# Engine assignment of the subtractions in the MLP's operand refill and in the first block's activation sums

A Trainium2 kernel in Tile, reviewed for correctness before it was run.

## The reference

~~~python
import math
import jax
import jax.numpy as jnp
from jax import lax
import numpy as np
D_MODEL = 1024
BATCH = 1
SEQ = 1024
DEPTH = 1
MEM_LEN = 256
MIX_W = 512
N_BRANCH = 3
S5_GROUP_CH = 16
S5_GROUPS = MIX_W // S5_GROUP_CH
S5_STATE = 64
GLA_HEADS = 4
GLA_DK = 64
GLA_DV = 128
GLA_GATE_RANK = 16
GLA_TAU = 16.0
GLA_CHUNK = 64
ATT_GROUPS = ((128, 1), (512, 4), (2048, 16))
ATT_HEADS_PER_GROUP = 4
N_ATT_HEADS = ATT_HEADS_PER_GROUP * len(ATT_GROUPS)
ATT_HEAD_DIM = MIX_W // ATT_HEADS_PER_GROUP
ATT_BLOCK = 128
ALIBI_MAX_EXP = 8.0
X_HEADS = 4
X_HEAD_DIM = D_MODEL // X_HEADS
D_FF = 4 * D_MODEL
RMS_EPS = 1e-6
PROJ_WIDTHS = (MIX_W,
               GLA_HEADS * GLA_DK,
               GLA_HEADS * GLA_DK,
               GLA_HEADS * GLA_DV,
               GLA_GATE_RANK,
               GLA_HEADS * GLA_DV,
               N_ATT_HEADS * ATT_HEAD_DIM,
               N_ATT_HEADS * ATT_HEAD_DIM,
               N_ATT_HEADS * ATT_HEAD_DIM,
               N_BRANCH * D_MODEL)
D_IN = sum(PROJ_WIDTHS)
kernel_name = 'hybrid_s5_gla_dilated_block'
def rms_norm(x, gain):
    xf = x.astype(jnp.float32)
    y = xf * lax.rsqrt(jnp.mean(xf * xf, axis=-1, keepdims=True) + RMS_EPS)
    return (y * gain.astype(jnp.float32)).astype(x.dtype)
def alibi_slopes(n):
    return 2.0 ** (-ALIBI_MAX_EXP * jnp.arange(1, n + 1, dtype=jnp.float32) / n)
def s5_branch(u, a_re, a_im, log_step, b_re, b_im, c_re, c_im, d_skip, w_glu, b_glu):
    f32 = jnp.float32
    bsz, seq, _ = u.shape
    uf = u.astype(f32)
    lam = lax.complex(a_re.astype(f32), a_im.astype(f32))
    step = jnp.exp(log_step.astype(f32))[:, None]
    lam_bar = jnp.exp(lam * step)
    b_bar = ((lam_bar - 1.0) / lam)[:, :, None] * lax.complex(b_re.astype(f32), b_im.astype(f32))
    ug = uf.reshape(bsz, seq, S5_GROUPS, S5_GROUP_CH).astype(jnp.complex64)
    bu = jnp.einsum('gpc,bsgc->bsgp', b_bar, ug)
    a_seq = jnp.broadcast_to(lam_bar, (1, seq) + lam_bar.shape)
    def combine(left, right):
        a_l, b_l = left
        a_r, b_r = right
        return a_r * a_l, a_r * b_l + b_r
    _, states = lax.associative_scan(combine, (a_seq, bu), axis=1)
    c_mat = lax.complex(c_re.astype(f32), c_im.astype(f32))
    y = jnp.einsum('gcp,bsgp->bsgc', c_mat, states).real.reshape(bsz, seq, MIX_W)
    y = y + d_skip.astype(f32) * uf
    g = jax.nn.gelu(y)
    return (g * jax.nn.sigmoid(g @ w_glu.astype(f32) + b_glu.astype(f32))).astype(u.dtype)
def gla_chunked(q, k, v, log_a):
    bsz, seq, nh, dk = q.shape
    dv = v.shape[-1]
    nc = seq // GLA_CHUNK
    def chunks(t):
        return t.reshape(bsz, nc, GLA_CHUNK, nh, t.shape[-1]).transpose(1, 0, 3, 2, 4)
    causal = jnp.tril(jnp.ones((GLA_CHUNK, GLA_CHUNK), dtype=bool))
    def step(state, inp):
        qc, kc, vc, lac = inp
        b = jnp.cumsum(lac, axis=2)
        inter = jnp.einsum('bhcd,bhde->bhce', qc * jnp.exp(b), state)
        diff = b[:, :, :, None, :] - b[:, :, None, :, :]
        decay = jnp.exp(jnp.where(causal[:, :, None], diff, -jnp.inf))
        scores = jnp.einsum('bhijd,bhjd->bhij', qc[:, :, :, None, :] * decay, kc)
        intra = jnp.einsum('bhij,bhje->bhie', scores, vc)
        b_end = b[:, :, -1:, :]
        new_state = jnp.exp(b_end[:, :, 0, :])[..., None] * state + jnp.einsum('bhjd,bhje->bhde', kc * jnp.exp(b_end - b), vc)
        return new_state, inter + intra
    state0 = jnp.zeros((bsz, nh, dk, dv), jnp.float32)
    _, out = lax.scan(step, state0, (chunks(q), chunks(k), chunks(v), chunks(log_a)))
    return out.transpose(1, 0, 3, 2, 4).reshape(bsz, seq, nh, dv)
def gla_branch(q, k, v, g_lr, r, w_gate, b_gate, g_out):
    f32 = jnp.float32
    bsz, seq, _ = q.shape
    qh = q.astype(f32).reshape(bsz, seq, GLA_HEADS, GLA_DK) * GLA_DK ** -0.5
    kh = k.astype(f32).reshape(bsz, seq, GLA_HEADS, GLA_DK)
    vh = v.astype(f32).reshape(bsz, seq, GLA_HEADS, GLA_DV)
    log_a = jax.nn.log_sigmoid(g_lr.astype(f32) @ w_gate.astype(f32) + b_gate.astype(f32)) / GLA_TAU
    log_a = log_a.reshape(bsz, seq, GLA_HEADS, GLA_DK)
    o = rms_norm(gla_chunked(qh, kh, vh, log_a), g_out)
    return (o.reshape(bsz, seq, MIX_W) * jax.nn.silu(r.astype(f32))).astype(q.dtype)
def dilated_window_attention(q, k, v, slopes, window, dilation):
    bsz, seq, hg, dh = q.shape
    sub_len = seq // dilation
    n_blk = -(-sub_len // ATT_BLOCK)
    pad_len = n_blk * ATT_BLOCK
    steps = window // dilation
    def to_sub(t):
        t = t.reshape(bsz, sub_len, dilation, hg, dh).transpose(0, 2, 1, 3, 4).reshape(bsz * dilation, sub_len, hg, dh)
        return jnp.pad(t, ((0, 0), (0, pad_len - sub_len), (0, 0), (0, 0)))
    def kv_blocks(t):
        tp = jnp.pad(t, ((0, 0), (ATT_BLOCK, 0), (0, 0), (0, 0)))
        prev = tp[:, :pad_len].reshape(-1, n_blk, ATT_BLOCK, hg, dh)
        cur = tp[:, ATT_BLOCK:].reshape(-1, n_blk, ATT_BLOCK, hg, dh)
        return jnp.concatenate([prev, cur], axis=2)
    qb = to_sub(q).reshape(-1, n_blk, ATT_BLOCK, hg, dh)
    kb = kv_blocks(to_sub(k))
    vb = kv_blocks(to_sub(v))
    scores = jnp.einsum('rnqhd,rnkhd->rnhqk', qb, kb) * dh ** -0.5
    blk = jnp.arange(n_blk)[:, None] * ATT_BLOCK
    q_pos = blk + jnp.arange(ATT_BLOCK)[None, :]
    k_pos = blk - ATT_BLOCK + jnp.arange(2 * ATT_BLOCK)[None, :]
    dist = q_pos[:, :, None] - k_pos[:, None, :]
    valid = (dist >= 0) & (dist <= steps) & (k_pos[:, None, :] >= 0)
    bias = -slopes[None, :, None, None] * (dilation * dist).astype(jnp.float32)[:, None]
    logits = jnp.where(valid[:, None], scores + bias, -jnp.inf)
    lse = jax.nn.logsumexp(logits, axis=-1)
    probs = jnp.exp(logits - lse[..., None])
    out = jnp.einsum('rnhqk,rnkhd->rnqhd', probs, vb).reshape(bsz, dilation, pad_len, hg, dh)[:, :, :sub_len]
    out = out.transpose(0, 2, 1, 3, 4).reshape(bsz, seq, hg, dh)
    lse = lse.transpose(0, 1, 3, 2).reshape(bsz, dilation, pad_len, hg)[:, :, :sub_len]
    lse = lse.transpose(0, 2, 1, 3).reshape(bsz, seq, hg)
    return out, lse
def dilated_branch(q, k, v):
    f32 = jnp.float32
    bsz, seq, _ = q.shape
    qh = q.astype(f32).reshape(bsz, seq, N_ATT_HEADS, ATT_HEAD_DIM)
    kh = k.astype(f32).reshape(bsz, seq, N_ATT_HEADS, ATT_HEAD_DIM)
    vh = v.astype(f32).reshape(bsz, seq, N_ATT_HEADS, ATT_HEAD_DIM)
    slopes = alibi_slopes(N_ATT_HEADS)
    outs, lses = [], []
    for g, (window, dilation) in enumerate(ATT_GROUPS):
        hs = slice(g * ATT_HEADS_PER_GROUP, (g + 1) * ATT_HEADS_PER_GROUP)
        o, lse = dilated_window_attention(qh[:, :, hs], kh[:, :, hs], vh[:, :, hs], slopes[hs], window, dilation)
        outs.append(o)
        lses.append(lse)
    outs = jnp.stack(outs, axis=2)
    weights = jax.nn.softmax(jnp.stack(lses, axis=2), axis=2)
    return jnp.sum(weights[..., None] * outs, axis=2).reshape(bsz, seq, MIX_W).astype(q.dtype)
def cross_attention(h, mem_n, w_q, w_kv, w_o):
    bsz, seq, _ = h.shape
    q = (h @ w_q).reshape(bsz, seq, X_HEADS, X_HEAD_DIM)
    k, v = jnp.split(mem_n @ w_kv, 2, axis=-1)
    k = k.reshape(bsz, MEM_LEN, X_HEADS, X_HEAD_DIM)
    v = v.reshape(bsz, MEM_LEN, X_HEADS, X_HEAD_DIM)
    scores = jnp.einsum('bshd,bmhd->bhsm', q, k).astype(jnp.float32) * X_HEAD_DIM ** -0.5
    probs = jax.nn.softmax(scores, axis=-1).astype(v.dtype)
    o = jnp.einsum('bhsm,bmhd->bshd', probs, v).reshape(bsz, seq, D_MODEL)
    return o @ w_o
def squared_relu_mlp(h, w_up, w_down):
    return jnp.square(jax.nn.relu(h @ w_up)) @ w_down
def setup_inputs(seed: int = 0) -> dict:
    key = jax.random.key(seed)
    ks = jax.random.split(key, 32)
    f32 = jnp.float32
    def nrm(k, shape, scale):
        return jax.random.normal(k, shape, f32) * scale
    def gain(k, shape):
        return 1.0 + 0.01 * jax.random.normal(k, shape, f32)
    return {
        'x': nrm(ks[0], (BATCH, SEQ, D_MODEL), 1.0),
        'mem': nrm(ks[1], (BATCH, MEM_LEN, D_MODEL), 1.0),
        'g_mix': gain(ks[2], (DEPTH, D_MODEL)),
        'w_in': nrm(ks[3], (DEPTH, D_MODEL, D_IN), D_MODEL ** -0.5),
        's5_a_re': -0.5 + nrm(ks[4], (DEPTH, S5_GROUPS, S5_STATE), 0.01),
        's5_a_im': math.pi * jnp.arange(S5_STATE, dtype=f32)[None, None, :] + nrm(ks[5], (DEPTH, S5_GROUPS, S5_STATE), 0.01),
        's5_log_step': jax.random.uniform(ks[6], (DEPTH, S5_GROUPS), f32, math.log(1e-3), math.log(1e-1)),
        's5_b_re': nrm(ks[7], (DEPTH, S5_GROUPS, S5_STATE, S5_GROUP_CH), (2 * S5_GROUP_CH) ** -0.5),
        's5_b_im': nrm(ks[8], (DEPTH, S5_GROUPS, S5_STATE, S5_GROUP_CH), (2 * S5_GROUP_CH) ** -0.5),
        's5_c_re': nrm(ks[9], (DEPTH, S5_GROUPS, S5_GROUP_CH, S5_STATE), S5_STATE ** -0.25),
        's5_c_im': nrm(ks[10], (DEPTH, S5_GROUPS, S5_GROUP_CH, S5_STATE), S5_STATE ** -0.25),
        's5_d': nrm(ks[11], (DEPTH, MIX_W), 1.0),
        'w_glu': nrm(ks[12], (DEPTH, MIX_W, MIX_W), MIX_W ** -0.5),
        'b_glu': nrm(ks[13], (DEPTH, MIX_W), 0.01),
        'w_gla_gate': nrm(ks[14], (DEPTH, GLA_GATE_RANK, GLA_HEADS * GLA_DK), GLA_GATE_RANK ** -0.5),
        'b_gla_gate': nrm(ks[15], (DEPTH, GLA_HEADS * GLA_DK), 0.01),
        'g_gla_out': gain(ks[16], (DEPTH, GLA_DV)),
        'w_branch': nrm(ks[17], (DEPTH, N_BRANCH, MIX_W, D_MODEL), MIX_W ** -0.5),
        'w_out': nrm(ks[18], (DEPTH, D_MODEL, D_MODEL), D_MODEL ** -0.5),
        'g_mem': gain(ks[19], (D_MODEL,)),
        'g_cross': gain(ks[20], (DEPTH, D_MODEL)),
        'w_xq': nrm(ks[21], (DEPTH, D_MODEL, D_MODEL), D_MODEL ** -0.5),
        'w_xkv': nrm(ks[22], (DEPTH, D_MODEL, 2 * D_MODEL), D_MODEL ** -0.5),
        'w_xo': nrm(ks[23], (DEPTH, D_MODEL, D_MODEL), D_MODEL ** -0.5),
        'g_mlp': gain(ks[24], (DEPTH, D_MODEL)),
        'w_up': nrm(ks[25], (DEPTH, D_MODEL, D_FF), D_MODEL ** -0.5),
        'w_down': nrm(ks[26], (DEPTH, D_FF, D_MODEL), D_FF ** -0.5),
        'g_final': gain(ks[27], (D_MODEL,)),
    }
def reference(x, mem, g_mix, w_in, s5_a_re, s5_a_im, s5_log_step, s5_b_re, s5_b_im, s5_c_re, s5_c_im, s5_d,
              w_glu, b_glu, w_gla_gate, b_gla_gate, g_gla_out, w_branch, w_out, g_mem, g_cross, w_xq, w_xkv,
              w_xo, g_mlp, w_up, w_down, g_final):
    bsz, seq, _ = x.shape
    mem_n = rms_norm(mem, g_mem)
    split_points = [int(p) for p in np.cumsum(PROJ_WIDTHS)[:-1]]
    for l in range(DEPTH):
        h = rms_norm(x, g_mix[l])
        (u_s5, q_gla, k_gla, v_gla, lr_gla, r_gla, q_att, k_att, v_att, gate_logits) = jnp.split(h @ w_in[l], split_points, axis=-1)
        y_a = s5_branch(u_s5, s5_a_re[l], s5_a_im[l], s5_log_step[l], s5_b_re[l], s5_b_im[l], s5_c_re[l], s5_c_im[l],
                        s5_d[l], w_glu[l], b_glu[l])
        y_b = gla_branch(q_gla, k_gla, v_gla, lr_gla, r_gla, w_gla_gate[l], b_gla_gate[l], g_gla_out[l])
        y_c = dilated_branch(q_att, k_att, v_att)
        branches = jnp.stack([y_a, y_b, y_c], axis=2)
        gates = jax.nn.sigmoid(gate_logits.reshape(bsz, seq, N_BRANCH, D_MODEL))
        merged = jnp.sum(gates * jnp.einsum('bsnc,ncd->bsnd', branches, w_branch[l]), axis=2)
        x = x + merged @ w_out[l]
        x = x + cross_attention(rms_norm(x, g_cross[l]), mem_n, w_xq[l], w_xkv[l], w_xo[l])
        x = x + squared_relu_mlp(rms_norm(x, g_mlp[l]), w_up[l], w_down[l])
    return rms_norm(x, g_final)
_drawn_inputs = setup_inputs
def setup_inputs(seed=0):
    import zlib
    import numpy as np
    out = dict(_drawn_inputs(seed))
    spreads = {}
    factors = {'g_mix': 7.238,
     's5_a_re': 64.0,
     'b_glu': 64.0,
     'b_gla_gate': 8.0,
     'g_gla_out': 8.0,
     'g_mem': 8.0,
     'g_cross': 8.0,
     'g_mlp': 36.762,
     'g_final': 38.744,
     's5_b_re': 2.961,
     's5_b_im': 2.891,
     's5_c_re': 3.052,
     's5_c_im': 2.79}
    for name, (base, spread) in spreads.items():
        noise = np.random.default_rng([zlib.crc32(name.encode()), seed]).standard_normal(out[name].shape)
        drawn = base * np.exp(spread * noise) if base else spread * noise
        out[name] = jnp.asarray(drawn.astype(out[name].dtype))
    for name, factor in factors.items():
        out[name] = (out[name] * factor).astype(out[name].dtype)
    return out
~~~

## The kernel before

This version passed the check below.

Parts that the change does not touch are left out, as marked.

~~~python
import math
from contextlib import ExitStack
import numpy as np
import concourse.bass as bass
import concourse.tile as tile
from concourse import mybir
F32 = mybir.dt.float32
F32R = mybir.dt.float32r
U8 = mybir.dt.uint8
AF = mybir.ActivationFunctionType
ALU = mybir.AluOpType
AX = mybir.AxisListType
PSUM = bass.MemoryType.PSUM
DRAM = bass.MemoryType.DRAM
P = 128
D = 1024
SEQ = 1024
NT = SEQ // P
KD = D // P
FF = 4096
MEM = 256
EPS = 1e-6
C_U, C_GQ, C_GK, C_GV, C_LR, C_AQ, C_AK, C_AV, C_GT = 0, 512, 768, 1024, 1536, 2064, 3600, 5136, 6672
LEVELS = (64, 32, 16, 8, 4, 2, 1)
DIL = (1, 4, 8)
L5 = 8
NCH = SEQ // L5
MW = 5
NI = 6
N_WARM = 14
GV_AT = 1
DEF2 = 4
LOOK = 3
A_S, A_2, A_K, B_K, M_K, H0_S, E_K = 2, 1, 6, 1, 4, 4, 7
OUT = (NT, P, KD, P)
NWAIT = 2
S5_SAVED = {"GTr": [4, 128], "GTi": [4, 128], "CLr": [576], "CLi": [576], "Tz": [8, 128], "ctab": [516], "stab": [516]}
MAGIC = 12582912.0
PI2 = (6.28125, 0.0019350051879882812, 2 * math.pi - 6.28125 - 0.0019350051879882812)
PI_IN = float(np.nextafter(np.float32(math.pi), np.float32(0)))
RATE = {"s5prep": 0.5, "s5a": 1.05, "gprep": 0.7, "gla": 1.0, "s5b": 1.0, "att": 0.75, "merge": 0.75, "tail": 1.5, "loadx": 0.1, "cross": 1.9, "cross2": 2.0, "norm1": 0.8, "norm2": 1.8, "roots": 1.0, "fin": 1.6, "yb": 0.8, "combine": 0.6, "combine2": 1.2, "refill": 1.0}
GLA_PRE = (0, 2, 4, 6, 8)
GLA_L0 = 4
GLA_SP = 2
GLA_LV = (0, 2, 4, 6)
GLA_OUT = (0, 2, 4, 5, 7, 9)
GLA_O1 = 4
GLA_PER = 16
GATES_EARLY = [(1, j) for j in range(4)] + [(0, j) for j in range(4)] + [(2, 0)]
# ... lines 50 to 70 left out
def body(tc, I, out):
    nc = tc.nc
    PE, V, S, G, SP = nc.tensor, nc.vector, nc.scalar, nc.gpsimd, nc.sync
    es = ExitStack()
    uid = [0]
    def T(pool, shape, tag, dt=F32, bufs=None):
        uid[0] += 1
        return pool.tile(shape, dt, tag=tag, name=f"{tag}_{uid[0]}", bufs=bufs)
    def pool(name, **kw):
        return tc.tile_pool(name=name, bufs=1, **kw)
# ... lines 81 to 88 left out
    pm = es.enter_context(tc.tile_pool(name="pm", bufs=3, space=PSUM))
    pq = es.enter_context(tc.tile_pool(name="pq", bufs=5, space=PSUM))
    dr = es.enter_context(tc.tile_pool(name="dr", bufs=1, space=DRAM))
# ... lines 92 to 100 left out
    def add(o, a, b, eng=None):
        return tt(eng or V, o, a, b, ALU.add)
    def sub(o, a, b, eng=None):
        return tt(eng or V, o, a, b, ALU.subtract)
    def ts(o, a, s1, op0, s2=None, op1=None, eng=None):
# ... lines 106 to 113 left out
    def split(hi, lo, src):
        S.copy(hi, src)
        sub(lo, src, f(hi))
    def mm(o, l, r, start=True, stop=True, on_top=False):
        PE.matmul(o, l, r, start=start, stop=stop, skip_group_check=on_top)
# ... lines 119 to 133 left out
    RSB = T(cst, [P, SEQ], "RSB")
    RSC = T(cst, [P, 8], "RSC")
# ... lines 136 to 148 left out
    H = [a.rearrange("p (k n) -> p k n", k=KD) for a in (A_hi, A_lo)]
# ... lines 150 to 159 left out
    SUMS = {ORD0: (), ORD: ((5, -2), (6, -1), (7, 1), (3, 5))}
    QUARTER = {1: (0, 0), 2: (1, 0), 4: (1, 1), 8: (0, 1)}
# ... lines 162 to 196 left out
    NB = FF // 256
# ... lines 198 to 207 left out
    HB = 1056
    class Stream:
# ... lines 210 to 255 left out
        def flush(self):
            while self.behind:
                self.behind.pop(0)()
        def tick(self):
            if self.todo:
                late, self.behind = self.behind, []
                hi, lo, q, n, g, nk = self.todo.pop(0)
                raw = self.raw[0][:, q % 2 * n:q % 2 * n + n]
                if g is None:
                    S.copy(hi, raw)
                    self.behind.append(lambda: sub(lo, raw, f(hi)))
                else:
                    for k in range(nk):
# ... lines 269 to 274 left out
                if q % 2:
                    self.raw.pop(0)
                    self.behind.append(self.load)
                for fn in late:
# ... lines 279 to 286 left out
        def quarter(self, i, half, m):
            if i not in self.rows:
                self.rows[i] = [self.raw.pop(0), self.raw.pop(0)]
                self.left[i] = [4, 4] if gains[i] == ORD else [2, 2]
            return self.rows[i][half][:, :4 * 256].rearrange("p (k c) -> p k c", k=4)[:, :, m * P:(m + 1) * P]
# ... lines 292 to 296 left out
        def tick7(self):
            if self.n_lo < self.n_hi:
                n = self.n_lo
                self.n_lo += 1
                hi, lo, src = self.parts[n]
                sub(lo, src, f(hi))
                i, x = self.queue7[n]
                if x in QUARTER:
# ... lines 305 to 324 left out
            else:
                if len(self.held) > 3:
                    if self.n_lo <= self.queue7.index(self.held[0]):
                        return
                    self.held.pop(0)
                out = T(*(ev, [P, 512], "e3") if self.n_sum % 2 else (self.pool7, [P, 512], "s7"), bufs=2).rearrange("p (k c) -> p k c", k=4)
                self.n_sum += 1
                self.held.append((i, 3 if x == 6 else x))
            self.sum_queue.pop(0)
            if x == 5:
                add(out, self.quarter(i, 0, 1), self.quarter(i, 1, 1), eng=G)
            elif x == 6:
                sub(out, self.sums[i, 5], self.quarter(i, 0, 0), eng=G)
            elif x == 7:
                sub(out, self.quarter(i, 0, 0), self.quarter(i, 0, 1), eng=G)
            else:
                sub(out, self.quarter(i, 1, 0), out, eng=G)
            self.sums[i, x] = out
            self.used(i, *{5: (0, 1), 6: (0,), 7: (0,), 3: (1,)}[x])
# ... lines 344 to 355 left out
        def end(self):
            self.parts.pop(self.done)
            self.done += 1
            if self.todo:
                self.tick()
        def next(self, ahead=True):
# ... lines 362 to 369 left out
            if ahead:
                self.begin(i + 1)
            hi, lo, k, c = self.hl.pop(i)
            return [x[:, :k * c].rearrange("p (k c) -> p k c", k=k) for x in (hi, lo)]
    ws = Stream()
    clock = [0.0, 0]
    TICK = 1280.0
# ... lines 377 to 379 left out
    def flush():
        while late:
            late.pop(0)[1]()
    def spend(ns):
        clock[0] += ns
        while clock[0] >= TICK:
            clock[0] -= TICK
            clock[1] += 1
            while late and late[0][0] <= clock[1]:
                late.pop(0)[1]()
            if clock[1] % 2 == 0:
                ws.tick()
# ... lines 392 to 411 left out
    SCN = 1.0 / 32
# ... lines 413 to 467 left out
    LR = T(gin, [P, NT, 16], "LR")
# ... lines 469 to 485 left out
    def s5a(p, prm):
        N = 16
# ... lines 488 to 531 left out
        mul(x2, m1, aim)
        sub(ci, x1, x2)
        mul(ci, ci, dn)
        yield
        tmp1, tmp2 = T(p, [P, N, 4], "pw1"), T(p, [P, N, 4], "pw2")
        def cmul(dst, a, b, n):
# ... lines 538 to 540 left out
            bi = PWi[:, :, s2:s2 + 1].to_broadcast(w)
            t1, t2 = tmp1[:, :, :n], tmp2[:, :, :n]
            mul(t1, PWr[:, :, s1], br)
            mul(t2, PWi[:, :, s1], bi)
            sub(PWr[:, :, d], t1, t2)
            mul(t1, PWr[:, :, s1], bi)
            mul(t2, PWi[:, :, s1], br)
            add(PWi[:, :, d], t1, t2)
        cmul((2, 3), (1, 2), 1, 1)
        cmul((3, 5), (1, 3), 2, 2)
        cmul((5, 9), (1, 5), 4, 4)
        yield
        Wr, Wi = T(p, [P, N, 16], "Wr"), T(p, [P, N, 16], "Wi")
        t1 = T(p, [P, N, 16], "wt1")
        w = [P, N, 16]
        crb, cib = cr.unsqueeze(2).to_broadcast(w), ci.unsqueeze(2).to_broadcast(w)
        mul(Wr, Br, crb)
        mul(t1, Bi, cib)
        sub(Wr, Wr, t1)
        mul(Wi, Bi, crb)
        mul(t1, Br, cib)
        add(Wi, Wi, t1)
        yield
        Bdr, Bdi = T(p, [P, N, 32], "Bdr"), T(p, [P, N, 32], "Bdi")
# ... lines 565 to 571 left out
        for _ in range(3):
            mul(r2c, rc, rc)
            mul(r2s, rs, rs)
            sub(r2c, r2c, r2s)
            mul(r2s, rc, rs)
            V.tensor_copy(rc, r2c)
# ... lines 578 to 582 left out
        for qd in range(4):
# ... lines 584 to 593 left out
            yield
            sub(Gr, Gr, gt)
            gt = T(p, [P, 4, L5, 16], "ct", bufs=2)
            lamB(Gi, PWr, Wi, V)
# ... lines 598 to 618 left out
            yield
            sub(CLr, CLr, ct)
            ct = T(p, [P, 4, 9, 16], "ct", bufs=2)
            lamC(CLi, PWr, Ci, V)
# ... lines 623 to 649 left out
            while n < NCH:
# ... lines 651 to 654 left out
                mul(x1[:, :, :n], stab[:, :, a], bs)
                sub(ctab[:, :, d], ctab[:, :, d], x1[:, :, :n])
                mul(stab[:, :, d], ctab[:, :, a], bs)
                mul(x1[:, :, :n], stab[:, :, a], bc)
# ... lines 659 to 733 left out
    HALVES = [(0, 512), (512, 1024)]
    THIRDS = [(0, 512), (512, 768), (768, 1024)]
# ... lines 736 to 796 left out
    def s5b(p, GH):
# ... lines 798 to 815 left out
        for qd in range(4):
# ... lines 817 to 819 left out
            SS = []
# ... lines 821 to 838 left out
            mul(Vi, Si, c1)
            sub(Vi, Vi, vb)
            yield
            load(qd + 1, ("GTr", "GTi"))
# ... lines 843 to 857 left out
            yield
            sub(Xr[:, :, 1:], Xr[:, :, 1:], va[:, :, :m])
            yield
            add(Xi[:, :, 1:], Xi[:, :, 1:], vb[:, :, :m])
# ... lines 862 to 864 left out
            CL = [cur[n].rearrange("p (a b) -> p a b", a=4) for n in ("CLr", "CLi")]
# ... lines 866 to 884 left out
    def gla_prep(p, B):
        LRT = [T(ev, [16, 512], "e1", bufs=2) for q in range(2)]
# ... lines 887 to 894 left out
        for i in range(len(seq) + 2):
            if i >= 2:
                q, hp = seq[i - 2]
                la, e = zs.pop(i - 2)
                stt(la, la, 0.0, e, ALU.min, ALU.subtract)
                for t in range(4):
# ... lines 901 to 925 left out
    def gla(p, B, GQ, GK, GV):
# ... lines 927 to 930 left out
        def tpair(tp, base):
# ... lines 932 to 936 left out
            def e0():
# ... lines 938 to 941 left out
                bb = b.rearrange("p h (t n) -> p h t n", n=P)
                sub(s["Ke"].rearrange("p h (t n) -> p h t n", n=P), bb[:, :, :, P - 1:P].to_broadcast([P, 2, 2, P]), bb)
                mul(s["dp"], q_, k_, eng=G)
            def e1():
# ... lines 946 to 968 left out
            def level(li, Hh, l0):
# ... lines 970 to 972 left out
                def ea():
                    E = r["E"] = T(p, [P, 2, 256], "E", bufs=2)
                    ev_ = r["ev"] = E.rearrange("p h (b x n) -> p h b x n", x=2, n=Hh)
                    ref = bv[:, :, :, 0, Hh - 1:Hh].to_broadcast([P, 2, nb, Hh])
                    sub(ev_[:, :, :, 1, :], bv[:, :, :, 1, :], ref, eng=G)
                    sub(ev_[:, :, :, 0, :], ref, bv[:, :, :, 0, :])
                    act(E, E, AF.Exp, scale=1.0 / 16)
                def eb():
                    E = r["E"]
# ... lines 982 to 1054 left out
        for tp in range(4):
            tpair(tp, tp * GLA_PER)
        ev_list.sort(key=lambda e: (e[0], e[1]))
        now = 0
        for tick, _, fn in ev_list:
# ... lines 1060 to 1075 left out
    GQ = T(gin, [P, 2, SEQ], "GQ")
    GK = T(gin, [P, 2, SEQ], "GK")
    GV = T(gin, [P, NT, 512], "GV")
    GB = T(gin, [P, 2, SEQ], "B")
# ... lines 1080 to 1095 left out
    def p2():
# ... lines 1097 to 1101 left out
        GH = state["GH"] = [T(ghp, [P, 4, SEQ], f"GH{x}", F32R) for x in range(2)]
# ... lines 1103 to 1111 left out
    GH = state["GH"]
    ypool, close_y = open_pool("yy")
    YA = [T(ypool, [P, 4, SEQ], f"YA{x}", F32R) for x in range(2)]
# ... lines 1115 to 1129 left out
    def branches(jobs, lgbuf):
# ... lines 1131 to 1144 left out
        for i, ((n, j, Y, src, dst, before), fi, h) in enumerate(seq):
# ... lines 1146 to 1150 left out
            fetch_m(i + 1)
            lg = lgs.pop(i)
            act(lg, lg, AF.Sigmoid)
            ps = mtile([P, 512])
            gemm(ps, both(lambda x, k: w[x][:, k, fi * P:(fi + 1) * P]),
                 both(lambda x, k: Y[x][:, k, h * 512:(h + 1) * 512]), 4)
            dst(fi, h, ps, lg, ms.pop(i, None))
    def lg01(i):
        return T(ypool, [P, 512], "lg") if i % 3 == 2 else T(ev, [P, 512], "e3", bufs=2)
# ... lines 1160 to 1182 left out
    def att(ip, g, h, q, k, v, O, st):
        d = DIL[g]
        two = g < 2
        bw = 256 if two else 128
        bias = biases.pop(0)
        sub_b = {0: 8, 1: 2, 2: 1}[g]
        units = [(h, b) for b in range(8)]
# ... lines 1190 to 1216 left out
        def stC(h, b):
            pt, kb, n = res.pop((h, b))
            if b % 4 == 0:
                oacc[0] = qtile([P, 512])
# ... lines 1221 to 1242 left out
    def merge(ip, O):
        Q = S if ip else SP
# ... lines 1245 to 1247 left out
        for g in range(3):
            d = DIL[g]
            L = T(opool, [16, 2, P], f"L{g}")
# ... lines 1251 to 1262 left out
        N = [16, P]
# ... lines 1264 to 1275 left out
        for g in range(3):
            sub(nn(nm[g], g), nn(mn, g), nv(g, 0))
            act(nm[g], nm[g], AF.Exp)
            yield
# ... lines 1280 to 1305 left out
        for u, (h, c) in enumerate(units):
            if u + 3 < len(units):
                wload(u + 3)
            wb = wbs.pop(u)
            sl = slice(c * 256, (c + 1) * 256)
            ya = T(ev, [P, 2, 256], "e2", bufs=2)
# ... lines 1312 to 1322 left out
    QS = -(float(P) ** -0.5)
# ... lines 1324 to 1348 left out
    for ip in range(2):
        Os_prev, Os = Os, []
        for g in range(3):
# ... lines 1352 to 1385 left out
            O = T(o0pool if g == 0 else opool, [P, 2, SEQ], f"O{g}", bufs=2 if g == 0 else 1)
# ... lines 1387 to 1398 left out
    def p4():
# ... lines 1400 to 1409 left out
        YC = state["YC"] = [T(yp, [P, 4, SEQ], f"YC{x}", F32R) for x in range(2)]
# ... lines 1411 to 1443 left out
    KT = [T(kvpool, [P, 4, MEM], f"kv{x}") for x in range(2)]
    VM = [T(kvpool, [P, D], f"kv{2 + x}") for x in range(2)]
    mpool, close_m = open_pool("mem")
    T(mpool, [P, 8], "pad")
    MT = [T(mpool, [P, KD, MEM], f"MT{x}", F32R) for x in range(2)]
    SSM = T(mpool, [P, MEM], "SSM")
    RSM = T(mpool, [P, MEM], "RSM")
    RCM = T(mpool, [P, 2], "RCM")
# ... lines 1452 to 1507 left out
    for j in range(4):
        tm(ws.next(), lambda t, ps: cps(VM[t][:, 256 * j:256 * (j + 1)], ps, RCM[:, t:t + 1]),
           lambda x, k, t: MT[x][:, k, t * P:(t + 1) * P], nt=2)
    close_m()
    for x in sd_n1:
        sides.finish(x)
    cpool, close_c = open_pool("crs")
    T(cpool, [P, 8], "pad")
    QX = [T(cpool, [P, 8, 512], f"qx{x}") for x in range(2)]
    OX = []
    SC = 1.0 / 16
    cross = {"done": 0}
    def cross_attention():
        units = [(p, h) for p in range(4) for h in range(4)]
        KS = [a[:, :8 * MEM].rearrange("p (k m) -> p k m", k=8) for a in (A_hi, A_lo)]
        VS = [a[:, 8 * MEM:16 * MEM].rearrange("p (t d) -> p t d", t=2) for a in (A_hi, A_lo)]
        qs, sc, pr_, pt_, po_ = {}, {}, {}, {}, {}
        prs = None
        def ksplit(h):
            split(*(x[:, 2 * h:2 * h + 2, :] for x in KS), KT[h // 2][:, 2 * (h % 2):2 * (h % 2) + 2, :])
        def vsplit(n):
            t, c = n % 2, slice(n // 2 * 512, n // 2 * 512 + 512)
            split(*(x[:, t, c] for x in VS), VM[t][:, c])
        def qsplit(u):
            if u >= len(units):
                return
            p, h = units[u]
            t = T(kvpool, [P, 2, 2, MEM], f"kv{u % 3}", F32R)
            hi, lo = t[:, 0], t[:, 1]
            q = QX[p // 2][:, 2 * h:2 * h + 2, p % 2 * 256:(p % 2 + 1) * 256]
            S.copy(hi, q)
            sub(lo, q, f(hi), eng=G)
            qs[u] = (hi, lo)
        def cA(u):
            p, h = units[u]
            qh, ql = qs.pop(u)
            ps = qtile([P, 2, MEM])
            for t in range(2):
                for i in range(2):
                    a = slice(t * P, (t + 1) * P)
                    kh, kl = (x[:, 2 * h + i, :] for x in KS)
                    mm(ps[:, t, :], qh[:, i, a], kh, start=(i == 0), stop=False)
                    mm(ps[:, t, :], qh[:, i, a], kl, start=False, stop=False)
                    mm(ps[:, t, :], ql[:, i, a], kh, start=False, stop=(i == 1))
            sc[u] = ps
        def cS(u):
            ps = sc[u]
            st = T(ev, [P, 4, 2], "cst", bufs=4)
            V.tensor_reduce(out=st[:, 0, :], in_=ps, op=ALU.max, axis=AX.X)
            ts(st[:, 1, :], st[:, 0, :], -SC, ALU.mult)
            sc[u] = ps, st
        def cE(u):
            ps, st = sc.pop(u)
            pr = T(ev, [P, 2, MEM], "e3", bufs=2) if u % 3 == 2 else prs[:, u % 3]
            for t in range(2):
                act(pr[:, t, :], ps[:, t, :], AF.Exp, scale=SC, bias=st[:, 1, t:t + 1], accum_out=st[:, 2, t:t + 1])
            pr_[u] = pr, st
        def cS2(u):
            pr, st = pr_[u]
            V.reciprocal(st[:, 3, :], st[:, 2, :])
            for t in range(2):
                ts(pr[:, t, :], pr[:, t, :], st[:, 3, t:t + 1], ALU.mult)
        def cB(u):
            pr, _ = pr_.pop(u)
            ps = qtile([P, 2, 256])
            for i in range(2):
                for t in range(2):
                    tr(ps[:, i, t * P:(t + 1) * P], pr[:, t, i * P:(i + 1) * P])
            pt_[u] = [T(ev, [P, 2, 256], nm, F32R, bufs=n) for nm, n in (("e2", 2), ("e1", 2))]
            split(*pt_[u], ps)
        def cC(u):
            p, h = units[u]
            ph, pl = pt_.pop(u)
            po = qtile([P, 2, 256])
            for dd in range(2):
                for i in range(2):
                    vh, vl = (x[:, i, h * 256 + dd * P:h * 256 + (dd + 1) * P] for x in VS)
                    mm(po[:, dd, :], vh, ph[:, i, :], start=(i == 0), stop=False)
                    mm(po[:, dd, :], vh, pl[:, i, :], start=False, stop=False)
                    mm(po[:, dd, :], vl, ph[:, i, :], start=False, stop=(i == 1))
            po_[u] = po
        def cD(u):
            p, h = units[u]
            po = po_.pop(u)
            k = slice(2 * h, 2 * h + 2)
            if p < 2:
                o = [x[:, 1, k, p * 256:(p + 1) * 256] for x in H2]
            else:
                if h == 0:
                    OX.append(T(cpool, [P, 2, 8, 256], f"qx{p - 2}", F32R))
                o = [OX[p - 2][:, x, k, :] for x in range(2)]
            split(*o, po)
            if h == 3:
                cross["done"] = p + 1
        ksplit(0)
        ksplit(1)
        yield
        qsplit(0)
        vsplit(0)
        yield
        ksplit(2)
        ksplit(3)
        yield
        qsplit(1)
        vsplit(1)
        yield
        vsplit(2)
        vsplit(3)
        yield
        prs = T(kvpool, [P, 2, 2, MEM], "kv3")
        def stage(fn, u):
            if 0 <= u < len(units):
                fn(u)
        for n in range(len(units) + 4):
            stage(cD, n - 4)
            qsplit(n + 2)
            stage(cA, n)
            stage(cS, n)
            yield
            stage(cB, n - 2)
            stage(cE, n)
            stage(cS2, n - 1)
            yield
            stage(cC, n - 3)
            yield
    def begin_cross():
        cross["side"] = sides.add(cross_attention(), RATE["cross"])
    for j in range(4):
        fm(ws.next(), lambda fi, h, ps: mul(QX[h][:, 2 * j + fi, :], ps, RSB[:, h * 512:(h + 1) * 512]),
           lambda x, k, h: H2[x][:, h, k, :], mid=begin_cross if j == 3 else None)
    def ready(pi, fi):
        cross["side"][1] = RATE["cross2"]
        while cross["done"] < (2, 3, 4)[pi]:
            sides._step(cross["side"])
    mis, close_mis = open_pool("mis", side="right")
    ws.pool7 = mis
    ng = T(cst, [P, 4], "ng")
    ts(ng, gv[:, 3, 0:4], -1.0, ALU.mult)
    BQ = {i: [a[:, n * 2048:(n + 1) * 2048] for a in (A_hi, A_lo)] for n, i in enumerate((1, 5, 2, 6))}
    def bq(i, k):
        return [x[:, k * 512:(k + 1) * 512] for x in BQ[i]]
    def msb(tag="fm"):
        return T(mis, [P, 512], "fm", bufs=4) if tag == "fm" else T(ev, [P, 512], tag, bufs=2)
    got2 = {"in": 0, "j": 0, "free": False, "end": False, "first": False}
    sd_n2 = []
    filled = {"n": 0, "r": 0}
    def combine():
        def gk(k):
            return gv[:, 3, k:k + 1]
        def x(h, d):
            return X[:, 4 * h:4 * h + 4, d, :]
        lag = []
        def behind(fn, *key):
            while lag:
                lag.pop(0)()
            if fn:
                lag.append(fn)
            for x in key:
                lag.append(lambda: filled.update({x: True}))
        def gsplit(i, k, src, g, *key):
            hi, lo = (tn(y) for y in bq(i, k))
            act(hi, src, AF.Copy, scale=g)
            behind(lambda: stt(lo, src, g, f(hi), ALU.mult, ALU.subtract), *key)
        def part(i, k, y, eng, *key):
            hi, lo = bq(i, k)
            S.copy(hi, y)
            behind(lambda: sub(lo, y, f(hi), eng=eng), *key)
        def half1(k):
            y = msb("e1")
            act(tn(y), x(1, k), AF.Copy, scale=gk(k))
            return y
        def t2(k, *key):
            stt(tn(t1[k]), x(1, k + 4), gk(k + 4), tn(t1[k]), ALU.mult, ALU.subtract)
            part(6, k, t1[k], V, *key)
        while got2["j"] < 2:
            yield
        t1 = []
        for k in range(4):
            gsplit(1, k, x(0, k), gk(k))
            y = half1(k)
            yield
            t1.append(msb())
            stt(tn(t1[k]), x(0, k), ng[:, k:k + 1], tn(y), ALU.mult, ALU.add)
            part(5, k, t1[k], V)
            yield
        behind(None)
        filled[1] = filled[5] = True
        while not got2["free"]:
            yield
        sd_c[1] = RATE["combine2"]
        for k in range(4):
            gsplit(2, k, x(0, k + 4), gk(k + 4), *((2,) if k == 3 else ()))
            yield
        for k in range(2):
            t2(k)
            yield
        while not got2["end"]:
            yield
        for k in range(4):
            gsplit(4, k, x(1, k), gk(k), *(("B12",) if k == 3 else ()))
            yield
        for k in range(4):
            gsplit(3, k, x(1, k + 4), gk(k + 4), *((3,) if k == 3 else ()))
            yield
        for k in range(2, 4):
            t2(k, *((6,) if k == 3 else ()))
            if k == 3:
                y = half1(0)
            yield
        for k in range(4):
            stt(tn(y), x(1, k + 4), gk(k + 4), tn(y), ALU.mult, ALU.subtract)
            part(7, k, y, V, *((7,) if k == 3 else ()))
            if k < 3:
                y = half1(k + 1)
            yield
        behind(None)
        while not got2["first"]:
            yield
        for k in range(4):
            stt(tn(t1[k]), x(0, k + 4), gk(k + 4), tn(t1[k]), ALU.mult, ALU.subtract)
            part(4, k, t1[k], V, *((4,) if k == 3 else ()))
            yield
        behind(None)
    sd_c = sides.add(combine(), RATE["combine"])
    def last_xo(j, pi):
        if j == -1 and pi == 2:
            sd_n2.extend(sides.add(roots(HALVES[h:h + 1], got2, h + 1, 2, mis), RATE["roots"]) for h in range(2))
        if pi == 2:
            got2["j"] = j + 4
        if j == 0:
            got2["in"] = 1 + (pi == 2)
            got2["free"] = True
    res_gemm(4, THIRDS, lambda x, k, pi: OX[pi - 1][:, x, k, :] if pi else H2[x][:, 1, k, :], last_xo, ready)
    close_c()
    close_kv()
    fpool, close_f = open_pool("ffn")
    for n, i in enumerate((7, 4, 3)):
        BQ[i] = [T(fpool, [P, 2048], f"b{n}{x}", F32R) for x in range(2)]
    got2["end"] = True
    ACT_d = T(dr, [NC7, 7, 4, P, 512], "ACT_d")
    ACR_d = T(dr, [NB - 4 * NC7, 2, 2, P, 512], "ACR_d")
    fills, loads, pend = [], [], []
    def refill():
        moved = False
        if pend:
            hi, lo, r, key, n = pend.pop()
            sub(lo, r, f(hi), eng=G if n % 5 == 4 else V)
            if not fills or fills[0][1] != key:
                filled[key] = True
            moved = True
        while len(loads) < 5 and len(loads) < len(fills):
            r = T(mis, [P, 512], "dg") if filled["r"] % 5 == 4 else msb()
            filled["r"] += 1
            SP.dma_start(r, fills[len(loads)][2])
            loads.append(r)
        if not fills or fills[0][0] > ws.done:
            return moved
        _, key, _, (hi, lo) = fills.pop(0)
        r = loads.pop(0)
        S.copy(hi, r)
        pend.append((hi, lo, r, key, filled["n"]))
        filled["n"] += 1
        return True
    def refilling():
        while True:
            refill()
            yield
    def need(key):
        while not filled.get(key):
            if not isinstance(key, tuple):
                sides._step(sd_c)
            else:
                assert refill(), key
    def group(i, key, n, ps, first, last=True):
        need(key)
        hi, lo = ws.part(n)
        for k in range(4):
            bh, bl = bq(i, k)
            mm(ps, hi[:, k, :], bh, start=(first and k == 0), stop=False, on_top=not first)
            mm(ps, hi[:, k, :], bl, start=False, stop=False, on_top=not first)
            mm(ps, lo[:, k, :], bh, start=False, stop=(k == 3), on_top=not first)
            if k < 3:
                spend(3 * 512 / 2.4)
        clock[0] += 3 * 512 / 2.4
        if last:
            ws.end()
    def seven(key, on):
        a, b = mtile([P, 512]), mtile([P, 512])
        c, d = qtile([P, 512]), qtile([P, 512])
        for i, ps in zip(ORD, (b, a, c, d, a, c, d)):
            group(i, key(i), ws.done, ps, i not in (2, 3, 4))
            if i in on:
                on[i](ps)
    R0, R1 = RSB[:, 0:512], RSB[:, 512:1024]
    def up(j):
        c, n = divmod(j, 4)
        whole = c == NC7
        def put(i, src):
            if whole:
                return
            SP.dma_start(ACT_d[c, i - 1, n], src)
        def put2(fi, h, src):
            if whole:
                SP.dma_start(ACR_d[n, fi, h], src)
        def relu2(o, src, rb):
            stt(o, src, 0.0, rb, ALU.max, ALU.mult)
            act(o, o, AF.Square)
        t = {}
        def result(i, h, rows, src, tag, put_i):
            if i not in t:
                t[i] = msb(tag)
            relu2(t[i], t[i] if src is None else src, (R0, R1)[h])
            if put_i:
                put(put_i, t[i])
            put2(rows, h, t[i])
        def sums():
            t1, t2, t4 = msb(), msb(), msb()
            u, v, r, w = (t[i] for i in "uvrw")
            sub(t1, u, r, eng=G)
            sub(t2, v, t1, eng=G)
            sub(u, v, u, eng=G)
            sub(t4, w, t2, eng=G)
            for i, y in ((5, t1), (6, t2), (7, u), (4, t4)):
                put(i, y)
        if j == 0:
            for h in range(2):
                for x in sd_n2[:h + 1]:
                    if h:
                        sides.finish(x)
                for q in range(2):
                    ps = (mtile, qtile)[q]([P, 512])
                    for half, i in enumerate(((1, 2), (4, 3))[h]):
                        group(i, "B12" if (h, i) == (1, 4) else i, 2 * q + half, ps, half == 0, h == 1)
                    if not h and not q:
                        sides.finish(sd_n2[0])
                    if h and not q:
                        need(7)
                    result("rwuv"[2 * h + q], h, q, ps, "e1" if h else "e2", ((1, 2), (None, 3))[h][q])
            got2["first"] = True
            defer(sums)
            return
        def got_6(ps):
            t["u"], t["v"] = msb("e1"), msb("e1")
            S.copy(t["u"], ps)
        def got_5(d):
            add(t["v"], t["v"], d)
            result("v", 1, 1, None, None, 3)
        def got_4(c_):
            t["w"] = msb("e2")
            add(t["w"], c_, t["u"])
            result("w", 0, 1, None, None, 2)
        def got_3(d):
            add(t["u"], t["u"], d)
            result("u", 1, 0, None, None, None)
            if not whole:
                defer(sums)
        seven(lambda i: i, {6: got_6, 1: lambda a: add(t["u"], t["u"], a), 7: lambda c_: add(t["v"], t["u"], c_), 5: got_5,
                            2: lambda a: result("r", 0, 0, a, "e2", 1), 4: got_4, 3: got_3})
    U = {}
    def down7(c, m):
        d0, d1 = 2 * m, 2 * m + 1
        def to(h, d, eng=None):
            x = X[:, 4 * h:4 * h + 4, d, :]
            return lambda t: add(x, x, tn(t), eng=eng)
        def got_6(b):
            if c == 0:
                U[m] = msb(("e1", "e2")[m // 2])
                S.copy(U[m], b)
            else:
                add(U[m], U[m], b)
        def got_1(a):
            add(U[m], U[m], a)
            if c == NC7 - 1:
                for h, d in ((1, d0), (0, d1), (1, d1)):
                    to(h, d)(U[m])
        seven(lambda i: (c, i), {6: got_6, 1: got_1, 7: to(1, d1), 5: to(1, d1), 2: to(0, d0), 4: to(0, d1), 3: to(1, d0)})
    acts = {}
    def store(t, q, n, eng):
        k = slice(q, q + n)
        eng.dma_start(out[t][:, k, :], X[:, t, k, :])
    def fin(a, b, ss, quick):
        n = (b - a) // P
        for _ in range(0 if quick else 3):
            yield
        r4 = T(ev, [P, 4], "rs4", bufs=3)[:, :n]
        root_a(r4, [[x[:, t:t + P] for x in ss] for t in range(0, b - a, P)])
        for _ in range(2):
            yield
        dg = diag(r4)
        yield
        ps = spread(dg)
        yield
        if quick:
            S.copy(RSB[:, b - P:b], ps[:, b - a - P:])
        for t in range(n):
            for q in range(0, KD, 4):
                c = X[:, a // P + t, q:q + 4, :]
                pool_ = quick and t == n - 1 and q == 4
                rs = RSB[:, b - P:b] if pool_ else ps[:, t * P:(t + 1) * P]
                mul(c, c, rs.unsqueeze(1).to_broadcast([P, 4, P]), eng=G if pool_ else V)
                store(a // P + t, q, 4, (SP, S)[q // 4] if quick else SP)
                yield
    def down(js, pieces, final):
        ac, w = [acts.pop(j) for j in js], [ws.next()]
        for a, b in pieces:
            group = 4 if len(js) > 1 and a == 0 else 1
            for d0 in range(0, KD, group):
                pss = [qtile([P, b - a]) for _ in range(group)]
                for i in range(len(js)):
                    for x in range(group):
                        d = d0 + x
                        gemm(pss[x], both(lambda x, k: w[i][x][:, k, d * P:(d + 1) * P]),
                             both(lambda x, k: ac[i][x][:, k, a:b]), 2, i == 0, i == len(js) - 1)
                        if i < len(w) < len(js):
                            w.append(ws.next(ahead=False))
                for x in range(group):
                    final(a, b, d0 + x, pss[x])
    def to_x(a, b, d, ps):
        c = X[:, a // P:b // P, d, :]
        add(c, c, tn(ps))
    def to_out(a, b, d, ps):
        c = X[:, a // P:b // P, d, :]
        add(c, c, tn(ps))
        q = RSB[:, a:b] if d == 0 else T(ev, [P, 512], "e3", bufs=2)[:, :b - a]
        act(tn(q), c, AF.Square, scale=SCN)
        if 0 < d < KD - 1:
            add(RSB[:, a:b], RSB[:, a:b], q, eng=G)
        act(c, c, AF.Copy, scale=gv[:, 4, d:d + 1])
        if d == KD - 2 and b == SEQ:
            for x in list(sides.live):
                sides.finish(x)
        if d == KD - 1:
            g = fin(a, b, [RSB[:, a:b], q], b == SEQ)
            if b < SEQ:
                sides.add(g, RATE["fin"])
                return
            for _ in g:
                pass
    def refills(block, tail):
        n0 = 7 * block - 3
        c = (block - NB + 1) // 4
        if not tail:
            for p_, i in enumerate(ORD):
                for k in range(4):
                    fills.append((n0 + p_ + 1, (c, i), ACT_d[c, i - 1, k], bq(i, k)))
            return
        for n in range(NB - 4 * NC7):
            acts[4 * NC7 + n] = a = [x.rearrange("p (f n) -> p f n", f=2) for x in BQ[ORD[n]]]
            for fi in range(2):
                for h in range(2):
                    fills.append((n0 + n + 1, ("tail", n), ACR_d[n, fi, h], [x[:, fi, h * 512:(h + 1) * 512] for x in a]))
    sd_f = None
    for j in range(NB):
        if j == NB - 1:
            flush()
            refills(j, False)
            sd_f = sides.add(refilling(), RATE["refill"])
        up(j)
    flush()
    for c in range(NC7):
        for m in range(4):
            if m == 3:
                refills(NB + 4 * c + 3, c == NC7 - 1)
            down7(c, m)
    for j in range(4 * NC7, NB - 2):
        need(("tail", j - 4 * NC7))
        down([j], HALVES, to_x)
# ... lines 1975 to 1982 left out
def _consts():
# ... lines 1984 to 2004 left out
    return {"c_ident": np.eye(P, dtype=np.float32), "c_lmask": lm.reshape(P, 7 * 64), "c_bias": bias,
            "c_id16": np.tile(np.eye(16, dtype=np.float32), (2, 1))}
# ... lines 2007 to 2024 left out
def kernel(**inputs):
# ... lines 2026 to 2029 left out
    for name, a in _layout(inputs).items():
        arrays[f"in_{name}_dram"] = a
        args[name] = nc.dram_tensor(f"in_{name}_dram", a.shape, mybir.dt.from_np(a.dtype), kind="ExternalInput").ap()
    out = nc.dram_tensor("out_0_dram", OUT, F32, kind="ExternalOutput").ap()
# ... lines 2034 to 2038 left out
~~~

## The change

The MLP runs a seven-product scheme. It forms sums of activation quarters, stores them to DRAM, and later reloads and splits them into hi/lo pairs for the down projection. The change puts every refill residual subtraction on VectorE, where one in five used to go to GpSimd, and drops the counter that chose between them. For the first up block only, the four activation-sum subtractions also move to VectorE, so their slots and stores are free sooner. Later blocks keep the sums on GpSimd.

~~~diff
--- before.py
+++ after.py
@@ -1649,9 +1649,9 @@
     def msb(tag="fm"):
         return T(mis, [P, 512], "fm", bufs=4) if tag == "fm" else T(ev, [P, 512], tag, bufs=2)
     got2 = {"in": 0, "j": 0, "free": False, "end": False, "first": False}
     sd_n2 = []
-    filled = {"n": 0, "r": 0}
+    filled = {"r": 0}
     def combine():
         def gk(k):
             return gv[:, 3, k:k + 1]
         def x(h, d):
@@ -1749,10 +1749,10 @@
     fills, loads, pend = [], [], []
     def refill():
         moved = False
         if pend:
-            hi, lo, r, key, n = pend.pop()
-            sub(lo, r, f(hi), eng=G if n % 5 == 4 else V)
+            hi, lo, r, key = pend.pop()
+            sub(lo, r, f(hi))
             if not fills or fills[0][1] != key:
                 filled[key] = True
             moved = True
         while len(loads) < 5 and len(loads) < len(fills):
@@ -1764,10 +1764,9 @@
             return moved
         _, key, _, (hi, lo) = fills.pop(0)
         r = loads.pop(0)
         S.copy(hi, r)
-        pend.append((hi, lo, r, key, filled["n"]))
-        filled["n"] += 1
+        pend.append((hi, lo, r, key))
         return True
     def refilling():
         while True:
             refill()
@@ -1822,12 +1821,13 @@
             put2(rows, h, t[i])
         def sums():
             t1, t2, t4 = msb(), msb(), msb()
             u, v, r, w = (t[i] for i in "uvrw")
-            sub(t1, u, r, eng=G)
-            sub(t2, v, t1, eng=G)
-            sub(u, v, u, eng=G)
-            sub(t4, w, t2, eng=G)
+            eng = G if j else V
+            sub(t1, u, r, eng=eng)
+            sub(t2, v, t1, eng=eng)
+            sub(u, v, u, eng=eng)
+            sub(t4, w, t2, eng=eng)
             for i, y in ((5, t1), (6, t2), (7, u), (4, t4)):
                 put(i, y)
         if j == 0:
             for h in range(2):
~~~

## The check

The check is the build for the chip, then a run in the instruction-level simulator with its race detector on. The run must end, and the outputs must be finite and agree with the reference within bounds. The ways it can end:

A. it passes
B. a data race: two accesses to the same memory (SBUF, PSUM or DRAM) that nothing orders, a PSUM bank conflict among them
C. a semaphore race: a wait that different increments can meet, or an increment or clear that is not ordered with a wait and can change what the wait sees
D. deadlock or hang: instructions wait on each other for ever, whether the build finds the cycle, the simulator stops, or the run times out
E. NaN or inf turns up in an output or on the way
F. wrong values: finite, but they differ from the reference by more than the check allows
G. a read of memory that was never written or still holds another tile's data, or an access out of bounds
H. the build refuses the kernel: no space, an operand or instruction that the hardware rules do not allow, or a check of the builder such as low-precision accumulation
I. the chip stops the program with an error

## The review, before the run

**Bookkeeping of the refill.** `pend.append((hi, lo, r, key))` matches `hi, lo, r, key = pend.pop()`, and no other shown line touches `pend`. `filled["n"]` was used only in the two removed places. What remains is `filled["r"]`, still initialised to 0, plus integer, tuple and `"B12"` keys. The omitted lines after the definition have no evident reason to read `filled["n"]`. `sub(lo, r, f(hi))` falls to `eng or V`, so a missing engine is valid.

**Which tile the old GpSimd case used.** Loads and fills are both popped in FIFO order, so fill n consumed load n. The tile with `filled["r"] % 5 == 4` (tag `dg`) was exactly the one GpSimd read. It keeps its own tag, and only its reader changes. At most five loads are outstanding: four `fm` and one `dg`. That matches `len(loads) < 5`.

**Order of `filled[key] = True`.** The flag is set after the `sub` is traced, as before. `need` therefore still places the consuming matmuls after the write of `lo` in code order, and Tile derives the wait from the tile access.

**`sums()` closure.** `eng = G if j else V` reads `j` from `up(j)`. Nothing in `up` rebinds it, and each call has its own frame, so the deferred run sees the right block. `eng` is local.

**Dependencies inside `sums`.** `t1 = u - r`, `t2 = v - t1`, `u = v - u` and `t4 = w - t2` keep their order. The third overwrites `u` in place after `t1` has read it. In-place VectorE subtraction already occurs elsewhere (`sub(r2c, r2c, r2s)`). The stores through `put` come after all four. The earlier DMA of `v` only reads, and nothing in `sums` writes `v`. The VectorE `stt` and ScalarE `Square` that produce r, u, v and w are ordered by tile access.

**Slots, the doubtful place.** At j = 0, `combine` may still hold the four `fm` tiles `t1[0..3]`, because its last loop starts only at `got2["first"] = True`. `sums` then wants three `fm` slots. Previously GpSimd waited for them, and now VectorE does. The last readers of `t1[k]` include VectorE work: the `stt` and the lagged `sub(lo, y, ...)` in `part(4, k, ...)`. If VectorE were bound to code order, a `sub(t4, ...)` traced before that lagged `sub` would block its own release.

An instruction without a slot is not ready, though, and the scheduler issues other ready VectorE work first. The last `combine` loop allocates no new `fm`, `e1` or `e2` tile. It needs only X, the gain tile `gv`, the `BQ[4]` tiles and `t1`, so by its operands it never waits on `sums`. The chain is `combine` part 4, then `fm` slots, then `sums`, then the `e1`/`e2` slots for `got_6` and later results of block 1. It has no back edge. The order of first writes per tag is also unchanged, because no shown tracing decision depends on the engine: `spend` is called from `group`, and `sub` shows no clock update.

**PSUM.** No operand of the moved instructions is in PSUM. `u`, `v`, `r`, `w`, `t1`, `t2`, `t4` and the refill tiles are SBUF tiles, so no bank is newly contended.

**Hardware rules.** All operands are full 128-partition tiles, so the Vector quadrant rule is met. Four of five refill subs already had this form on VectorE, with the same F32R `lo`.

**Numerics.** These are the same fp32 subtractions in the same order. The Trainium skill's "GPSIMD Engine Reference" gives VectorE roughly twice the speed for two-input elementwise work. The move changes timing, with no change of formula.

**DRAM.** `ACT_d` is still written by SP DMAs and read by SP DMAs through a pool tile, with the same traced order.

Least trust: the `fm` handover between `combine` and `sums` in block 0.

Chances: A 94%, B 1%, C 0.5%, D 2.5%, E 0.3%, F 0.7%, G 0.4%, H 0.5%, I 0.1%.

Forecast: A

## The result

The version deadlocked.

~~~text
DeadlockException: Deadlock detected!
Tile e3_2168_14526 (needed by I-14527, InstTensorTensor from kernel.py::98) is waiting for a slot of tag 'e3' of pool 'ev' (bufs=2); all of that tag's slots are held by e3_2134_14274, e3_2165_14489.
Tile fm_2158_14443 (needed by I-14446, InstTensorTensor from kernel.py::98) is waiting for a slot of tag 'fm' of pool 'mis' (bufs=4); all of that tag's slots are held by fm_2084_13827, fm_2089_13862, fm_2094_13901, fm_2100_13967.
If the tiles on a line above must be live at the same time, raise bufs= for their tag or give some of them another tag.
  line 2034, in kernel: with tile.TileContext(nc) as tc:
~~~

## The repair

A later version passed the same check. Against the failing version:

~~~diff
--- before.py
+++ after.py
@@ -1814,21 +1814,20 @@
         t = {}
         def result(i, h, rows, src, tag, put_i):
             if i not in t:
                 t[i] = msb(tag)
             relu2(t[i], t[i] if src is None else src, (R0, R1)[h])
             if put_i:
                 put(put_i, t[i])
             put2(rows, h, t[i])
         def sums():
-            t1, t2, t4 = msb(), msb(), msb()
             u, v, r, w = (t[i] for i in "uvrw")
-            eng = G if j else V
+            eng, t1, t2, t4 = (G, msb(), msb(), msb()) if j else (V, r, T(mis, [P, 512], "dg"), w)
             sub(t1, u, r, eng=eng)
             sub(t2, v, t1, eng=eng)
             sub(u, v, u, eng=eng)
             sub(t4, w, t2, eng=eng)
             for i, y in ((5, t1), (6, t2), (7, u), (4, t4)):
                 put(i, y)
         if j == 0:
             for h in range(2):
                 for x in sd_n2[:h + 1]:
~~~

## Why

**Who waits.** The `fm` line names a tile of pool `mis`, tag `fm`, `bufs=4`, which `msb()` hands out. The waiter is `fm_2158_14443`, needed by I-14446. If tiles and instructions share one numbering, 14443, 14444 and 14445 are the three calls in `t1, t2, t4 = msb(), msb(), msb()`. I-14446 is then the first subtraction, `sub(t1, u, r, eng=eng)`.

**Who holds.** The holders 2084, 2089, 2094 and 2100 are not consecutive, so they are not from an earlier `sums`. They fit `t1.append(msb())` in `combine`, once per `k`. Refills, the other shown user of `fm`, are queued only from `j == NB - 1`. So this is the `sums` of block 0, the one call that the change put on VectorE.

**Code order.** The holders are written first, in `combine`. They are last used in its final loop, behind `while not got2["first"]`. That loop runs a VectorE `stt` into `t1[k]`, then `part(4, k, t1[k], V)`, which is a ScalarE copy and a lagged VectorE `sub`. `up(0)` sets `got2["first"] = True` and, with nothing between, calls `defer(sums)`. The final loop therefore cannot be traced before `sums` is queued. How the two interleave depends on `defer` and the side scheduler, which are partly left out.

**The cycle.** I-14446 on VectorE waits for an `fm` slot. All four belong to `t1[0..3]`, and each is given up only after VectorE work of that last loop. At the stall not even `t1[0]` was free, so some of its accessors had not run; the likely reading is that this VectorE work had not got past the waiting subtraction.

In the version before, the same subtraction was on GpSimd, and any wait for a slot stood there. The shown accessors of `t1[k]` are VectorE and ScalarE instructions, so they could run, and the slots came free.

**The `e3` line.** `e3_2168` fits a weight sum of the stream, made on GpSimd with `eng=G`. Tile 2165 was created after 2158, and split residuals such as `sub(lo, src, f(hi))` in `tick7` run on VectorE. The `e3` wait therefore looks like a consequence. The repair changes no `e3` line and passes, which supports that.

**The repair.** One line removes the fault: `eng, t1, t2, t4 = (G, msb(), msb(), msb()) if j else (V, r, T(mis, [P, 512], "dg"), w)`. In block 0 `t1` overwrites `r`, `t4` overwrites `w`, and `t2` takes tag `dg`. The `sums` of block 0 then asks for no `fm` slot. The arithmetic stays right: `r` is last needed by the first subtraction and `w` by the last, and Tile orders the earlier stores of both before the overwrites.

This is a cure, because the wait of block 0's `sums` for an `fm` slot is gone. Deleting the old `msb()` line belongs to the same step. VectorE stays the engine for block 0, so VectorE alone was not the fault. The combination with the `fm` request was.

**Unrelated.** The refill edits (`pend` without `n`, `sub(lo, r, f(hi))` on VectorE) are untouched by the repair, and no refill is queued in block 0. Leaving `sums` on GpSimd in every block, with the refill edits kept, should also work; not run.

**Not settled.** The exact rule by which the scheduler kept later VectorE work behind I-14446 is not shown, nor is the full path by which `e3_2134` stayed held.

## On a chip

The build stops, so no program reaches the chip. If this order were issued anyway it would hang: the Trainium skill's "PSUM — Partial Sum Buffer" calls the VectorE queue strict FIFO, so a subtraction waiting for a later VectorE instruction would never start. That is an inference from the skill page and the code; no chip run is shown.

## The review in hindsight

The review chose A but named the exact place: "the `fm` handover between `combine` and `sums` in block 0". It even wrote "If VectorE were bound to code order, a `sub(t4, ...)` traced before that lagged `sub` would block its own release."

The wrong step came next: "An instruction without a slot is not ready, though, and the scheduler issues other ready VectorE work first." That ready work may be reordered was taken as a guarantee that it would be, and the danger was closed on that alone. "It has no back edge", said of the chain, then counted only data and slots and left out the engine that both sides share.

The shown code had the warning. `fm` has four slots and `combine` holds four tiles. Their release runs through `part(4, k, t1[k], V)` and a VectorE `stt`. `got2["first"] = True` stands directly before `defer(sums)`, so that release work can only be traced after `sums` is queued. Before the change the waiter sat on GpSimd, which none of the shown release work uses. Moving it to VectorE added the one edge that closes the loop. This was worth far more than 2.5% on D.

## What to carry to other kernels

When an instruction moves to another engine, list the slots it may wait for and the engine of every instruction that must run before those slots are released. If the waiter now shares an engine with release work traced after it, treat engine order as an edge and look for a cycle; do not count on the scheduler to pass the waiter. A temporary written in place over an operand that is read for the last time, or kept in a tag that is free then, avoids the wait for the contended slot; check that the overwrite is still ordered after every earlier reader of the operand, stores included.
